# A change to a kernel

A Trainium2 kernel in raw Bass. Each change is traced through the code before it is run; then its result is given, and at the end why.

## The inputs

From the reference program:

~~~python
D_MODEL = 1024
BATCH = 1
SEQ = 256
DEPTH = 1
SSD_INNER = D_MODEL
SSD_HEAD_DIM = 64
SSD_HEADS = SSD_INNER // SSD_HEAD_DIM
SSD_GROUPS = 4
SSD_STATE = 128
SSD_CHUNK = 128
SSD_CONV = 4
SSD_BC = SSD_GROUPS * SSD_STATE
SSD_CONV_CH = SSD_INNER + 2 * SSD_BC
DT_MIN = 0.001
DT_MAX = 0.1
ATT_HEAD_DIM = 64
ATT_HEADS = D_MODEL // 128
ATT_INNER = ATT_HEADS * ATT_HEAD_DIM
Q_BLOCK = 128
N_GROUPS = 4
EXPERTS_PER_GROUP = 4
N_EXPERTS = N_GROUPS * EXPERTS_PER_GROUP
TOP_K = 2
EXPERT_FF = D_MODEL // 2
IN_SIZES = (SSD_INNER, SSD_CONV_CH, SSD_HEADS, ATT_INNER, ATT_INNER, ATT_INNER, ATT_HEADS, D_MODEL, D_MODEL)
N_IN = sum(IN_SIZES)
N_MOD = 6
DEEPNORM_ALPHA = (2 * DEPTH) ** 0.25
DEEPNORM_BETA = (8 * DEPTH) ** -0.25
LN_EPS = 1e-5
DEPTH_2 = 2
HEAD_DIM = 64
ROPE_THETA = 10000.0
NORM_EPS = 1e-6
QUERY_BLOCK = 128
N_MEM = 256
SWA_HEADS = 8
SWA_KV_HEADS = 2
SWA_WINDOW = 128
NSA_HEADS = 8
NSA_KV_GROUPS = 2
NSA_CMP_BLOCK = 32
NSA_CMP_STRIDE = 16
NSA_SEL_BLOCK = 64
def setup_inputs(seed=0):
    out = dict(first_inputs(seed))
    for name, value in second_inputs(seed + 1).items():
        if name != "x":
            out[name + "_2"] = value
    return out
def setup_inputs(seed=0):
    import zlib
    import numpy as np
    out = dict(_drawn_inputs(seed))
    spreads = {}
    factors = {'b_mod': 3.553,
     'conv_b': 5.441,
     'd_skip': 3.688,
     'ssd_norm_w': 4.55,
     'b_router_group': 6.046,
     'b_router_expert': 8.0,
     'swa_sinks_2': 3.651,
     'nsa_pe_k_2': 8.0,
     'mla_q_norm_2': 3.851,
     'norm_xattn_2': 3.464}
    for name, (base, spread) in spreads.items():
        noise = np.random.default_rng([zlib.crc32(name.encode()), seed]).standard_normal(out[name].shape)
        drawn = base * np.exp(spread * noise) if base else spread * noise
        out[name] = jnp.asarray(drawn.astype(out[name].dtype))
    for name, factor in factors.items():
        out[name] = (out[name] * factor).astype(out[name].dtype)
    return out
~~~

## The kernel

This version passes the check below. Parts that the changes do not touch are left out, as marked.

~~~python
import itertools
from contextlib import ExitStack
import numpy as np
import concourse.bass as bass
from concourse import mybir
F32 = mybir.dt.float32
F32R = mybir.dt.float32r
I32 = mybir.dt.int32
ALU = mybir.AluOpType
ACT = mybir.ActivationFunctionType
AX_X = mybir.AxisListType.X
P = 128
SEQ = 256
TB = SEQ // P
D = 1024
KD = D // P
HALF = 512
# ... lines 18 to 20 left out
SSD_HEADS, SSD_P, SSD_GROUPS, SSD_N = 16, 64, 4, 128
# ... lines 22 to 29 left out
FF = D // 2
KF = FF // P
# ... lines 32 to 37 left out
LAYERS = 2
HEADS, HD = 8, 64
CMP_BLOCK, CMP_STRIDE = 32, 16
N_CMP = (SEQ - CMP_BLOCK) // CMP_STRIDE + 1
CMP = N_CMP + 1
# ... lines 43 to 53 left out
SLOT = KD * HALF
# ... lines 55 to 57 left out
    def __init__(self, ap, full, free, given=0):
        self.ap, self.full, self.free, self.given = ap, full, free, given
        self.start, self.per, self.uses, self.total = {}, {}, {}, given
# ... lines 61 to 73 left out
    def nth(self, part, name, rnd=0):
        return self.start[part] + rnd * self.per[part] + self.uses[part][rnd if part == "layer" else 0].index(name) + 1
class Steps:
    def __init__(self, eng, sem):
        self.eng, self.sem, self.base, self.n, self.rnd, self.per = eng, sem, 0, 0, 0, 0
    def begin(self, rnd, per):
        self.n, self.rnd, self.per = 0, rnd, per
    def done(self, ins):
        ins.then_inc(self.sem, 1)
        self.n += 1
    def settle(self):
        self.eng.wait_ge(self.sem, self.base + self.rnd * self.per + self.n)
# ... lines 86 to 89 left out
class Named:
    def __init__(self, sem, **parts):
        self.sem, self.parts, self.start, total = sem, {}, {}, 0
# ... lines 93 to 95 left out
        self.total = total
    def at(self, part, name, rnd=0):
        names = self.parts[part]
        if isinstance(names, tuple):
            return self.start[part] + rnd * len(names[0]) + names[rnd].index(name) + 1
        return self.start[part] + rnd * len(names) + names.index(name) + 1
# ... lines 102 to 112 left out
FOX_STEPS = [("fox", pp, qb) for pp in range(2) for qb in range(TB)]
SWA_STEPS = [("swa", pp, qb) for pp in range(2) for qb in range(TB)]
CMP_STEPS = [("cmp", 0, qb) for qb in range(TB)]
SEL_STEPS = [("sel", pp, qb) for pp in range(2) for qb in range(TB)]
WIN_STEPS = [("win", pp, qb) for pp in range(2) for qb in range(TB)]
MLA_STEPS = [("mla", pp, qb) for pp in range(2) for qb in range(TB)]
X_STEPS = [("x", pp, qb) for pp in range(2) for qb in range(TB)]
MIXER_STEPS = SWA_STEPS + SEL_STEPS + CMP_STEPS + WIN_STEPS + MLA_STEPS
LAYER_STEPS = MIXER_STEPS + X_STEPS
# ... lines 122 to 126 left out
    done = sum(GATE_PARTS_AT[:n])
# ... lines 128 to 135 left out
SPLIT_X = [f"{tag}{i}" for tag, n in (("mix", 4), ("oa", 2), ("ob", 2), ("oc", 2), ("mem", 4), ("mg", 4), ("hx", 4), ("ox", 2), ("hf", 4)) for i in range(n)]
# ... lines 137 to 140 left out
def step_tag(step):
    return f"{step[0]}{step[1]}{step[2]}"
def heads_of(step):
    return 2 if step[0] == "x" else 4
def keys_of(step):
    return SEQ if step[2] == 1 or step[0] == "x" else P
# ... lines 147 to 155 left out
    place, at, landed = {}, 0, [0] * SLOTS
# ... lines 157 to 167 left out
    return place
PLACE = place_chunks()
def down_order(l):
# ... lines 171 to 177 stand in the diff
            return ctx.enter_context(nc.sbuf_tensor(name, shape, dt))
        def sem(name):
            return ctx.enter_context(nc.semaphore(name))
# ... lines 181 to 187 left out
        ident = sb("ident", [P, P])
# ... lines 189 to 191 left out
        cmp_mask = sb("cmp_mask", [P, TB, CMP])
# ... lines 193 to 228 left out
        den = sb("den", [P, 4, HEADS])
        rden = sb("rden", [P, 2, HEADS])
        sink_neg = sb("sink_neg", [P, HEADS])
        sink_e = sb("sink_e", [P, 4, HEADS])
# ... lines 233 to 246 left out
        def view(at, *shape):
            n = int(np.prod(shape))
            assert at + n <= ARENA, (at, shape)
            v = arena[:, at:at + n]
            if len(shape) == 2:
                v = v.rearrange("p (a b) -> p a b", b=shape[1])
            elif len(shape) == 3:
                v = v.rearrange("p (a b c) -> p a b c", b=shape[1], c=shape[2])
            return v
        GATES_AT = 12 * D + CONV_TILES * (SEQ + CONV_K - 1) + TB * D
        at = 0
# ... lines 258 to 306 left out
        probs_t = view(at + 2048, 4, 2, P)
# ... lines 308 to 311 left out
        PW = C_G
        at = 0
        proj = view(at, TB, PW)
# ... lines 315 to 326 left out
        merged = view(at, TB, D)
        at += 2048
        kt = view(at, 8, SEQ)
        at += 2048
# ... lines 331 to 337 stand in the diff
        at += 1024
        lat = view(at, TB, MLA_Q + MLA_KV)
        new_v = view(at, TB, HALF)
        at += TB * (MLA_Q + MLA_KV)
# ... lines 342 to 345 left out
        cmp_v = view(at, HEADS, HD)
        at += HEADS * HD
        assert at <= S_AT, (at, S_AT)
        rope_tmp = view(S_AT, 1, 2048)
        kc_twice = view(S_AT + 2048, TB, HALF)
# ... lines 351 to 357 stand in the diff
        mem_t = view(S_AT, KD, SEQ)
        assert at <= ARENA, at
        QT_AT, LAT_AT = TB * PW + TB * 3 * D + 2816, TB * PW + TB * 3 * D + 2816 + 8192
# ... lines 361 to 382 left out
        ROT_AT, KT_AT = QT_AT - 2816, QT_AT + 2048
        o_low = {"a": view_r("oa_low", LAT_AT - 1024, KF, SEQ), "b": view_r("ob_low", SLOT, KF, SEQ), "c": view_r("oc_low", ROT_AT, KF, SEQ)}
        o_high = {"a": view_r("oa_high", ROT_AT + 1024, KF, SEQ), "b": view_r("ob_high", KT_AT, KF, SEQ), "c": view_r("oc_high", KT_AT + 1024, KF, SEQ)}
# ... lines 386 to 393 left out
        G0, G1 = bank("g0", 0, 1), bank("g1", 1, 1)
        S, PT = bank("s", 2, 2), bank("p", 4, 2)
        O, X = bank("o", 6, 1), bank("x", 7, 1)
# ... lines 397 to 447 left out
        x_high = Named(sem("x_high"), layer=(LAYERS, SPLIT_X))
# ... lines 449 to 470 left out
        rows = Named(sem("rows_ready"), first=(1, ["h_left", "h_right", "gy0", "gy1", "mg0", "mg1", "h2_0", "h2_1"]),
                     layer=(LAYERS, ["swa", "nsa", "twice", "lat", "mk", "blk", "hcv", "mla_v", "ob", "mem", "merged"]))
        masked = Named(sem("scores_masked"), first=(1, [step_tag(s) for s in FOX_STEPS]), layer=(LAYERS, [step_tag(s) for s in LAYER_STEPS]))
        probs = Named(sem("probs_ready"), first=(1, [step_tag(s) for s in FOX_STEPS]), layer=(LAYERS, [step_tag(s) for s in LAYER_STEPS]))
# ... lines 475 to 480 stand in the diff
        used = {}
        def chunk(eng, part, name, rnd=0):
            slot, count, per = PLACE[part, name]
# ... lines 484 to 489 left out
        def gate_number(name, q, rnd):
            return len(GATE_PARTS) * rnd + GATE_PARTS.index((name, q)) + 1
# ... lines 492 to 497 left out
        def _(pe):
            def claim(b, name, rnd=0):
                v = b.turn(name, rnd)
                if not (isinstance(v, int) and v == 0):
                    pe.wait_ge(b.free, v)
# ... lines 503 to 509 left out
            def turned(part, tag, n, rnd=0, first=None):
                for r in range(max(0, n - 2) if first is None else first, n):
                    b = (X, O)[r % 2]
                    pe.wait_ge(b.free, b.nth(part, f"{tag}{r}", rnd))
            def turn_rows(tag, pieces, rnd=0, size=P, ready={}, first=0):
                for r in range(2 * first, len(pieces), 2):
                    if r // 2 in ready:
                        pe.wait_ge(*ready[r // 2])
                    b = (X, O)[r // 2 % 2]
                    claim(b, f"{tag}{r // 2}", rnd)
                    for i, piece in enumerate(pieces[r:r + 2]):
                        for tb in range(TB):
                            ins = pe.transpose(b.ap[0:size, i * SEQ + tb * P:i * SEQ + (tb + 1) * P], piece(tb), ident[:, :])
                    ins.then_inc(b.full, 1)
# ... lines 524 to 567 left out
            def score_step(part, step, q, kk, rnd=0):
                kind, pp, qb = step
# ... lines 570 to 582 left out
            def turn_probs(part, step, rnd=0):
                tag, kbs = step_tag(step), keys_of(step) // P
# ... lines 585 to 592 left out
            def output_step(part, step, v, rnd=0, width=HD):
                tag, kbs = step_tag(step), keys_of(step) // P
                claim(O, tag, rnd)
                pe.wait_ge(PT.free, PT.nth(part, tag, rnd))
                for i in range(heads_of(step)):
                    for b in range(kbs):
                        ins = pe.matmul(O.ap[:, i * width:(i + 1) * width], probs_t[:, i, b, :], v(step, i, b),
                                        start=b == 0, stop=b == kbs - 1)
                ins.then_inc(O.full, 1)
# ... lines 602 to 683 left out
                pe.wait_ge(rows.sem, rows.at("first", ("h_left", "h_right")[half]))
# ... lines 685 to 709 left out
                pe.wait_ge(low_ready.sem, low_ready.at("first", "xbc0"))
# ... lines 711 to 724 left out
            pe.wait_ge(low_ready.sem, low_ready.at("first", "xbc0a"))
# ... lines 726 to 804 left out
                pe.wait_ge(rows.sem, rows.at("first", f"gy{tb}"))
                turn_block("gy", tb, lambda k: ssd_y[:, tb, k * P:(k + 1) * P])
            def mg_block(tb):
                pe.wait_ge(rows.sem, rows.at("first", f"mg{tb}"))
# ... lines 809 to 838 left out
                pe.wait_ge(rows.sem, rows.at("first", f"h2_{tb}"))
# ... lines 840 to 966 left out
                    pe.wait_ge(x_ready.sem, x_ready.at("layer", f"ffn{r // 2}", l - 1))
# ... lines 968 to 974 left out
            for l in range(LAYERS):
# ... lines 976 to 1002 left out
                pe.wait_ge(low_ready.sem, low_ready.at("layer", "g0a", l))
                w = keys(high_of("g0", l), KD, HALF), keys(ring_r[:, PLACE["layer", "g0"][0], :], KD, HALF)
                product_rows("layer", "g0", "g0", (mix_high, mix_low), w, KD, 0, HALF, l,
                             midway=lambda: pe.wait_ge(low_ready.sem, low_ready.at("layer", "g0", l)))
                pe.wait_ge(rows.sem, rows.at("layer", "lat", l))
# ... lines 1008 to 1018 left out
                pe.wait_ge(rows.sem, rows.at("layer", "twice", l))
                turn_rows("nsc", [pair(kc_twice, 0, i) for i in range(4)], l)
                pe.wait_ge(rows.sem, rows.at("layer", "swa", l))
# ... lines 1022 to 1037 left out
                def mixer_scores(n):
                    step = MIXER_STEPS[n]
                    kind, pp, qb = step
                    if kind == "cmp":
                        claim(S, step_tag(step), l)
                        for pr, f in itertools.product(range(4), range(2)):
                            ins = pe.matmul(S.ap[:, f * HALF + pr * CMP:f * HALF + (pr + 1) * CMP], kt[f * HD:(f + 1) * HD, 4 + pr, qb * P:(qb + 1) * P],
                                            cmp_k[f * HD:(f + 1) * HD, f * CMP:(f + 1) * CMP], start=True, stop=True)
                        ins.then_inc(S.full, 1)
                    elif kind in ("sel", "win"):
                        at_k = 2 + (kind == "win")
                        score_step("layer", step, qt[:, 4:8, :], kt[:, at_k:at_k + 1, :], l)
                    else:
                        score_step("layer", step, qt, kt, l)
                def mixer_turn(n):
                    step = MIXER_STEPS[n]
# ... lines 1054 to 1074 stand in the diff
                turn_rows("nsq", [pair(nsa_q, 0, i) for i in range(4)]
                          + [lambda tb: nsa_k[:, tb, 0:P], lambda tb: nsa_k[:, tb, P:2 * P]], l)
                mixer_scores(1)
                for n in range(len(MIXER_STEPS)):
# ... lines 1079 to 1081 left out
                    if n + 2 == len(SWA_STEPS):
                        turned("layer", "nsq", 3, l)
                    if n + 2 == FIRST_CMP:
                        turned("layer", "nsr", 2, l)
                        pe.wait_ge(X.free, X.nth("layer", "cmpkv", l))
                    if n + 2 == FIRST_MLA:
                        pe.wait_ge(rows.sem, rows.at("layer", "mla_v", l))
                        turn_rows("mq", [lambda tb, h=h: mla_q[:, tb, h * MLA_QK:(h + 1) * MLA_QK] for h in range(HEADS)], l, MLA_QK)
# ... lines 1090 to 1093 left out
                    if n == AT_CMPH:
                        w = ring[:, PLACE["layer", "cmp"][0], 0:2 * 16 * HD].rearrange("p (v j n) -> p v j n", v=2, j=16)
                        chunk(pe, "layer", "cmp", l)
                        pe.wait_ge(rows.sem, rows.at("layer", "blk", l))
                        claim(X, "cmph", l)
                        for v in range(2):
                            for j in range(16):
                                ins = pe.matmul(X.ap[0:HD, v * 2 * CMP:(v + 1) * 2 * CMP], w[:, v, j, :], cmp_blk[:, v, j, :], start=j == 0, stop=j == 15)
                        ins.then_inc(X.full, 1)
                        used["layer", "cmp"] = (X, "cmph")
                    if n == AT_CMPKV:
                        pe.wait_ge(rows.sem, rows.at("layer", "hcv", l))
                        claim(X, "cmpkv", l)
                        pe.matmul(X.ap[:, 0:2 * CMP], w2_k[:, :, :].rearrange("p a b -> p (a b)"),
                                  cmp_h[:, 2, :, :].rearrange("p g n -> p (g n)"), start=True, stop=True)
                        pe.matmul(X.ap[:, 64:64 + HD], cmp_hv[:, :, :, :].rearrange("p g h n -> p (g h n)"), w2_v[:, :], start=True, stop=True)\
                            .then_inc(X.full, 1)
                    if n == 0:
                        gate_part("g1", 0, [1])
# ... lines 1113 to 1124 stand in the diff
                    turn_rows("mg", [lambda tb, k=k: merged[:, tb, k * P:(k + 1) * P] for k in range(4 * r + 4)], l, first=2 * r)
                def query_half(r):
# ... lines 1127 to 1138 stand in the diff
                product_rows("layer", "brc", "brc1", (o_high["c"], o_low["c"]), w, KF, HALF, HALF, l)
                turned("layer", "mem", 4, l)
                def merged_ready():
                    pe.wait_ge(rows.sem, rows.at("layer", "merged", l))
# ... lines 1143 to 1145 left out
                turned("layer", "mg", 2, l, 0)
                product_rows("layer", "out0", "out0", (mg_high, h_low), split_chunk("out0", KD, HALF, l), KD, 0, HALF, l,
                             midway=lambda: turned("layer", "mg", 4, l))
# ... lines 1149 to 1169 left out
                queries(1, 0, KD).then_inc(G0.full, 1)
                queries(2, KD // 2, KD)
                pe.wait_ge(G0.free, G0.nth("layer", "xq", l))
                score_step("layer", X_STEPS[0], qt, kt, l)
                queries(3, 0, KD).then_inc(G1.full, 1)
# ... lines 1175 to 1180 left out
                pe.wait_ge(G1.free, G1.nth("layer", "xq", l))
                score_step("layer", X_STEPS[2], qt, kt, l)
                pe.wait_ge(G0.free, G0.nth("layer", "memv", l))
# ... lines 1184 to 1188 left out
                pe.wait_ge(O.free, O.nth("layer", step_tag(X_STEPS[1]), l))
# ... lines 1190 to 1208 left out
                pe.wait_ge(O.free, O.nth("layer", step_tag(X_STEPS[-1]), l))
# ... lines 1210 to 1239 left out
                pe.wait_ge(rstd_ready.sem, rstd_ready.at("layer", "ffn", l))
# ... lines 1241 to 1404 left out
            sync.wait_ge(rows.sem, rows.at("first", "h2_1"))
# ... lines 1406 to 1498 left out
                pool.wait_ge(var_ready.sem, var_ready.at("first", name))
# ... lines 1500 to 1508 left out
        def _(act):
# ... lines 1510 to 1528 left out
            def take(part, name, dst, func=ACT.Copy, scale=1.0, rnd=0, only=range(2)):
                for i in only:
# ... lines 1531 to 1533 left out
                    src = b.ap[:, 0:d.free_size()]
                    if len(d.shape) == 3:
                        src = src.rearrange("p (a n) -> p a n", n=d.shape[2])
                    elif len(d.shape) == 4:
                        src = src.rearrange("p (a b n) -> p a b n", b=d.shape[2], n=d.shape[3])
# ... lines 1539 to 1549 left out
            def turned_high(tag, tiles, dst, rnd, gains=None, start=0):
                for k in range(start, tiles):
                    b, i = (X, O)[k // 2 % 2], k % 2
                    if i == 0:
                        act.wait_ge(b.full, b.nth("layer", f"{tag}{k // 2}", rnd))
                    if gains is not None:
                        ins = act.activation(dst[:, k, :], b.ap[:, i * SEQ:(i + 1) * SEQ], ACT.Copy, scale=gains[:, k:k + 1])
                    elif i == 1:
                        ins = act.activation(dst[:, k - 1:k + 1, :], b.ap[:, :].rearrange("p (k n) -> p k n", n=SEQ), ACT.Copy)
                    if i == 1:
                        ins.then_inc(x_high.sem, 1)
# ... lines 1561 to 1719 left out
            for l in range(LAYERS):
                def done(tag):
                    b = banks_of("layer", tag)[1]
                    return b.full, b.nth("layer", tag, l)
# ... lines 1724 to 1732 left out
                    act.wait_ge(x_ready.sem, x_ready.at("layer", "ffn1", l - 1))
# ... lines 1734 to 1737 left out
                act.wait_ge(rstd_ready.sem, rstd_ready.at("layer", "mix", l))
# ... lines 1739 to 1760 left out
                act.wait_ge(var_ready.sem, var_ready.at("layer", "qn", l))
                square_rows("layer", "kvn", lambda tb: proj[:, tb, C_KV:C_KR], lambda tb: lat[:, tb, MLA_Q:], l)
                act.activation(branch_g[:, :, :], proj[:, :, C_BG:C_QA], ACT.Tanh, scale=0.5).then_inc(bg_tanhed, 1)
# ... lines 1764 to 1767 left out
                def make_gate_high(name, q):
                    slot, count, per = PLACE["layer", name]
                    act.wait_ge(landed[slot], count + l * per)
                    if name != "g1":
                        before = f"g{int(name[1:]) - 1}"
                        if q == KD // 2 - 1:
                            act.wait_ge(G1.full, G1.nth("layer", before, l))
                        else:
                            act.wait_ge(gate_used, (KD // 2 - 1) * (5 * l + int(name[1:]) - 2) + q + 1)
                    act.activation(gate_high_w[q], gate_piece(name, q, ring), ACT.Copy).then_inc(gate_high, 1)
# ... lines 1778 to 1780 left out
                for i in range(2):
                    for tb, b in enumerate(G):
# ... lines 1783 to 1786 left out
                        act.activation(new_v[:, tb, i * SEQ:(i + 1) * SEQ].rearrange("p (h d) -> p h d", d=HD), kv[:, :, HD:], ACT.Copy).then_inc(b.free, 1)
                        if i == 0:
                            if tb == 1:
                                act.wait_ge(rows.sem, rows.at("layer", "swa", l))
# ... lines 1791 to 1800 left out
                def mixer_exp(n):
# ... lines 1802 to 1805 left out
                    act.wait_ge(masked.sem, masked.at("layer", step_tag(step), l))
                    act.activation(scores[:, n % 2, 0, 0:P], scores[:, n % 2, 0, 0:P], ACT.Exp, scale=-1.0).then_inc(probs.sem, 1)
                mixer_exp(0)
                for n, step in enumerate(MIXER_STEPS):
                    if n + 1 < len(MIXER_STEPS):
                        mixer_exp(n + 1)
                    act.wait_ge(PT.full, PT.nth("layer", step_tag(step), l))
                    if step[0] == "cmp":
                        act.activation(probs_t[:, 0, 0, :], PT.ap[:, 0:P], ACT.Copy).then_inc(PT.free, 1)
# ... lines 1815 to 1821 left out
                    if n == AT_CMPH:
                        act.wait_ge(X.full, X.nth("layer", "cmph", l))
                        act.activation(cmp_h[:, 0:2].rearrange("p v g n -> p (v g n)"), X.ap[0:HD, 0:4 * CMP], ACT.Tanh, scale=0.5).then_inc(cmp_tanhed, 1)
# ... lines 1825 to 1828 left out
                    if n + 2 < len(MIXER_STEPS):
                        for part in gate_parts(n + 2):
                            make_gate_high(*part)
                    if n == FIRST_MLA:
                        act.wait_ge(rows.sem, rows.at("layer", "mla_v", l))
                        make_high("bra", l)
# ... lines 1835 to 1841 stand in the diff
                square_rows("layer", "mem", lambda tb: mem_rows[:, tb, :], lambda tb: mem_t[:, :, :].rearrange("p k n -> p (k n)")[:, tb * D:(tb + 1) * D], l)
                turned_high("mem", KD // 2, mem_high, l, g_col[:, G_MEM:])
                make_high("memk", l, done("brb1"))
                turned_high("mem", KD, mem_high, l, g_col[:, G_MEM:], KD // 2)
                make_high("out0", l, done("brc1"))
                for half in range(2):
                    take("layer", "memk", lambda j: kt[:, 2 * j:2 * j + 2, :], rnd=l, only=[half])
                    turned_high("mg", (half + 1) * KD // 2, mg_high, l, start=half * KD // 2)
                make_high("out1", l, done("memk"))
                make_high("xq", l, done("out0"))
                turned_high("hx", KD, hx_high, l, g_col[:, G_XATTN:])
# ... lines 1853 to 1858 left out
                act.wait_ge(squares.sem, squares.at("layer", "xattn", l))
# ... lines 1860 to 1870 left out
                if l + 1 == LAYERS:
                    act.dma_start(x_gain[:, :], t["norm_final_2"].rearrange("(a n) -> a n", a=1).broadcast_to([P, D])).then_inc(in_ln, 16)
                square_rows("layer", "ffn", lambda tb: x_rows[:, tb, :], lambda tb: h_rows[:, tb, :], l)
                act.wait_ge(X.full, X.nth("layer", "root", l))
                act.activation(root_row[:, 0, :], X.ap[:, 0:SEQ], ACT.Copy).then_inc(X.free, 1)
                def hidden_high(c):
                    act.wait_ge(G1.free, G1.nth("layer", f"gu{c}", l))
                    act.activation(ff_high[:, 2 * c:2 * c + 2, :], ff_t[:, 2 * c:2 * c + 2, :], ACT.Copy).then_inc(ff_high_ready, 1)
                for c in range(KFF // 2):
                    act.wait_ge(G0.free, G0.nth("layer", f"gu{c}", l))
# ... lines 1881 to 1893 left out
                act.wait_ge(x_ready.sem, x_ready.at("layer", f"ffn{tb}", LAYERS - 1))
                act.activation(h_rows[:, tb, :], x_rows[:, tb, :], ACT.Square, accum_out=square_sum[:, tb:tb + 1]).then_inc(squares.sem, 1)
        @block.vector
        def _(dve):
            st = Steps(dve, dve_steps)
            def over(v, n):
                return v.unsqueeze(2).broadcast_to([v.shape[0], v.shape[1], n])
            def across(v, n):
                return v.unsqueeze(1).broadcast_to([v.shape[0], n, v.shape[1]])
            def gain_turned(part, tag, tiles, dst, gains, rnd=0):
                for r in range((tiles + 1) // 2):
                    b, n = (X, O)[r % 2], min(2, tiles - 2 * r)
                    dve.wait_ge(b.full, b.nth(part, f"{tag}{r}", rnd))
                    dve.tensor_tensor(dst[:, 2 * r:2 * r + n, :], b.ap[:, 0:n * SEQ].rearrange("p (k n) -> p k n", n=SEQ),
                                      over(gains[:, 2 * r:2 * r + n], SEQ), ALU.mult).then_inc(b.free, 1)
            def turned_low(tag, tiles, dst, high, rnd, gains=None, start=0):
                for k in range(start, tiles):
                    b, i = (X, O)[k // 2 % 2], k % 2
                    if i == 0:
                        dve.wait_ge(x_high.sem, x_high.at("layer", f"{tag}{k // 2}", rnd))
                    if gains is not None:
                        ins = dve.scalar_tensor_tensor(dst[:, k, :], b.ap[:, i * SEQ:(i + 1) * SEQ], gains[:, k:k + 1],
                                                       high[:, k, :].bitcast(F32), ALU.mult, ALU.subtract)
                    elif i == 1:
                        ins = dve.tensor_tensor(dst[:, k - 1:k + 1, :], b.ap[:, :].rearrange("p (k n) -> p k n", n=SEQ),
                                                high[:, k - 1:k + 1, :].bitcast(F32), ALU.subtract)
                    if i == 1:
                        ins.then_inc(b.free, 1)
            def make_low(name, part="layer", rnd=0):
                n, slot = chunk_size(name), PLACE[part, name][0]
                dve.wait_ge(high_ready.sem, high_ready.at(part, *in_round(name, rnd)))
                dve.tensor_tensor(ring_r[:, slot, 0:n], ring[:, slot, 0:n], high_of(name, rnd)[:, 0:n].bitcast(F32), ALU.subtract).then_inc(low_ready.sem, 1)
# ... lines 1926 to 1950 left out
            def mask_step(part, step, rnd=0):
                kind, pp, qb = step
# ... lines 1953 to 1980 left out
            def finish_step(part, step, dst, rnd=0, gate=None, width=HD, first=False):
                tag = step_tag(step)
                n = masked.parts[part].index(tag)
                nh = heads_of(step)
                total, inv = den[:, n % 4, 0:nh], rden[:, n % 2, 0:nh]
                dve.wait_ge(probs.sem, probs.at(part, tag, rnd))
                if step[0] == "swa":
                    st.done(dve.tensor_tensor(total, total, sink_e[:, n % 4, 4:8], ALU.add))
                    st.settle()
                st.done(dve.reciprocal(inv, total))
                st.settle()
                if gate is not None:
                    inv4 = inv.rearrange("p (f r) -> p f r", f=2)
                    st.done(dve.tensor_tensor(inv4, inv4, gate, ALU.mult))
                    st.settle()
                dve.wait_ge(O.full, O.nth(part, tag, rnd))
                o4 = O.ap[:, 0:nh * width].rearrange("p (i d) -> p i d", d=width)
                if gate is None or first:
                    if len(dst.shape) == 4:
                        o4 = o4.rearrange("p (f r) d -> p f r d", f=2)
                        w = over(inv, width).rearrange("p (f r) d -> p f r d", f=2)
                    else:
                        w = over(inv, width)
                    dve.tensor_tensor(dst, o4, w, ALU.mult).then_inc(O.free, 1)
                    return None
                dve.tensor_tensor(o_tmp[:, :, :], o4, over(inv, width), ALU.mult).then_inc(O.free, 1)
                dve.wait_ge(O.free, O.nth(part, tag, rnd))
                return dve.tensor_tensor(dst, dst, o_tmp[:, :, :].rearrange("p (f r) d -> p f r d", f=2), ALU.add)
# ... lines 2009 to 2025 left out
            def crossed(o):
                return lambda s: o[:, s[2], :].rearrange("p (f a r d) -> p f a r d", f=2, a=2, d=HD)[:, :, s[1], :, :]
# ... lines 2028 to 2031 left out
            def add_modulation(i, ks=range(KD)):
# ... lines 2033 to 2037 left out
                w, total = keys(place, KD, HALF), mod_cols(i)
# ... lines 2039 to 2053 left out
            def take_modulation(i):
# ... lines 2055 to 2057 left out
                dst, src = mod_cols(i), b.ap[:, 0:HALF]
                if i // 2 == 4:
                    dst, src = by_group(dst), in_groups(src)
# ... lines 2061 to 2085 left out
                dve.wait_ge(rows.sem, rows.at("first", name))
# ... lines 2087 to 2095 left out
                dve.wait_ge(high_ready.sem, high_ready.at("first", name))
# ... lines 2097 to 2209 left out
            for pp, b in enumerate((S, PT)):
                sums = b.ap[:, :].rearrange("p (i n) -> p i n", n=SEQ)
# ... lines 2212 to 2236 left out
            for r in range(4):
# ... lines 2238 to 2240 left out
                src = b.ap[:, :].rearrange("p (h d) -> p h d", d=SSD_P)
# ... lines 2242 to 2266 left out
                dve.wait_ge(squares.sem, squares.at("first", f"gy{tb}"))
                dve.tensor_scalar(var_in[:, one_tb], square_sum[:, one_tb], 1.0 / D, LN_EPS, ALU.mult, ALU.add).then_inc(var_ready.sem, 1)
                dve.wait_ge(rstd_ready.sem, rstd_ready.at("first", f"gy{tb}"))
# ... lines 2270 to 2332 left out
                dve.wait_ge(rstd_ready.sem, rstd_ready.at("first", f"ln1_{tb}"))
# ... lines 2334 to 2342 left out
                dve.wait_ge(rstd_ready.sem, rstd_ready.at("first", f"h2_{tb}"))
# ... lines 2344 to 2541 left out
            for l in range(LAYERS):
                if l:
                    mix_low_half(l, 1)
                dve.wait_ge(squares.sem, squares.at("layer", "mix", l))
                dve.tensor_scalar(var_in[:, :], square_sum[:, :], 1.0 / D, RMS_EPS, ALU.mult, ALU.add).then_inc(var_ready.sem, 1)
                dve.wait_ge(rstd_ready.sem, rstd_ready.at("layer", "mix", l))
# ... lines 2548 to 2580 left out
                dve.wait_ge(rows.sem, rows.at("layer", "swa", l))
                rope([(by_head(nsa_q[:, tb, :]), by_head(proj[:, tb, C_BQ:C_KC]), tb) for tb in range(TB)]
                     + [(by_head(nsa_k[:, tb, 0:P]), by_head(proj[:, tb, C_KS:C_VS]), tb) for tb in range(TB)]
                     + [(by_head(nsa_k[:, tb, P:]), by_head(proj[:, tb, C_KW:C_VW]), tb) for tb in range(TB)], hh, cos64, sin64).then_inc(rows.sem, 1)
# ... lines 2585 to 2587 left out
                ins.then_inc(rows.sem, 1)
                for half, name in enumerate(("g0a", "g0")):
                    slot, part = PLACE["layer", "g0"][0], slice(half * SLOT // 2, (half + 1) * SLOT // 2)
                    dve.wait_ge(high_ready.sem, high_ready.at("layer", name, l))
                    dve.tensor_tensor(ring_r[:, slot, part], ring[:, slot, part], high_of("g0", l)[:, part].bitcast(F32), ALU.subtract).then_inc(low_ready.sem, 1)
                st.done(rms_rows("layer", "qn", MLA_Q, RMS_EPS, lambda tb: proj[:, tb, C_QA:C_KV], lambda tb: lat[:, tb, 0:MLA_Q], l))
                rms_rows("layer", "kvn", MLA_KV, RMS_EPS, lambda tb: proj[:, tb, C_KV:C_KR], lambda tb: lat[:, tb, MLA_Q:], l).then_inc(rows.sem, 1)
# ... lines 2595 to 2597 left out
                def make_gate_low(name, q):
                    dve.wait_ge(gate_high, gate_number(name, q, l))
                    dve.tensor_tensor(gate_piece(name, q, ring_r), gate_piece(name, q, ring), gate_high_w[q].bitcast(F32), ALU.subtract).then_inc(gate_low, 1)
# ... lines 2601 to 2606 left out
                dve.wait_ge(rows.sem, rows.at("layer", "nsa", l))
# ... lines 2608 to 2619 left out
                ins.then_inc(rows.sem, 1)
                def make_blocks():
# ... lines 2622 to 2624 left out
                    for v in range(2):
                        for half in range(2):
                            lanes = slice(HD * half, HD * half + HD)
                            for hi in range(2):
                                src = kc_t[lanes, v, :, 16 * hi:16 * hi + SEQ].rearrange("p g (n j a) -> p j g n a", j=8, a=2)[:, :, :, :, half]
# ... lines 2630 to 2634 left out
                    ins.then_inc(rows.sem, 1)
                def gate_blocks():
                    dve.wait_ge(cmp_tanhed, l + 1)
                    dve.scalar_tensor_tensor(cmp_h[:, 2:4].rearrange("p v g n -> p (v g n)"), cmp_h[:, 0:2].rearrange("p v g n -> p (v g n)"), 1.0,
                                             X.ap[0:HD, 0:4 * CMP], ALU.add, ALU.mult).then_inc(X.free, 1)
                    dve.wait_ge(X.free, X.nth("layer", "cmph", l))
                    dve.tensor_copy(cmp_hv[:, :, :, :], cmp_h[:, 3].unsqueeze(2).broadcast_to([HD, 2, HEADS // 2, CMP])).then_inc(rows.sem, 1)
                def take_blocks():
                    dve.wait_ge(X.full, X.nth("layer", "cmpkv", l))
                    st.done(dve.tensor_copy(cmp_k[:, :], X.ap[:, 0:2 * CMP]))
                    dve.tensor_tensor(cmp_v[:, :, :], across(X.ap[:, 64:64 + HD], HEADS), over(head_of[:, :], HD), ALU.mult).then_inc(X.free, 1)
                def block_scores(n):
                    return scores[:, n % 2, 0, 0:P].rearrange("p (h n) -> p h n", n=CMP)
                def mask_blocks(n, step):
# ... lines 2649 to 2662 left out
                    dve.tensor_tensor(s8, s8, over(neg_max[:, n % 2, :], CMP), ALU.subtract).then_inc(masked.sem, 1)
                def total_blocks(n, step):
                    dve.wait_ge(probs.sem, probs.at("layer", step_tag(step), l))
                    st.done(dve.tensor_reduce(den[:, n % 4, :], block_scores(n), AX_X, ALU.add))
                    st.settle()
                    st.done(dve.tensor_scalar(den[:, n % 4, :], den[:, n % 4, :], 0.5, None, ALU.max))
                    st.settle()
                    st.done(dve.reciprocal(rden[:, n % 2, :], den[:, n % 4, :]))
                    st.settle()
# ... lines 2672 to 2684 stand in the diff
                    step = MIXER_STEPS[n]
                    if step[0] == "cmp":
                        mask_blocks(n, step)
                    else:
# ... lines 2689 to 2714 stand in the diff
                    if n + 2 < len(MIXER_STEPS):
                        for part in gate_parts(n + 2):
                            make_gate_low(*part)
                    if n == 3:
                        for r, b in ((1, O), (2, X)):
                            dve.wait_ge(b.free, b.nth("layer", f"nsq{r}", l))
                        dve.tensor_copy(mla_v, new_v).then_inc(rows.sem, 1)
# ... lines 2722 to 2724 left out
                        gate_blocks()
                    if n == AT_CMPKV:
                        take_blocks()
# ... lines 2728 to 2734 stand in the diff
                        for tb, b in enumerate(banks_of("layer", f"br{name}{half}")):
                            m = merged[:, tb, half * HALF:(half + 1) * HALF]
                            g = gate_t[:, tb, j * D + half * HALF:j * D + (half + 1) * HALF]
# ... lines 2738 to 2746 left out
                    if j == 0:
                        make_low("brc", rnd=l)
                        rms_rows("layer", "mem", D, RMS_EPS, lambda tb: mem_rows[:, tb, :], lambda tb: mem_rows[:, tb, :], l).then_inc(rows.sem, 1)
# ... lines 2750 to 2753 left out
                ins.then_inc(rows.sem, 1)
# ... lines 2755 to 2767 left out
                dve.wait_ge(squares.sem, squares.at("layer", "xattn", l))
                dve.tensor_scalar(var_in[:, :], square_sum[:, :], 1.0 / D, RMS_EPS, ALU.mult, ALU.add).then_inc(var_ready.sem, 1)
                dve.wait_ge(rstd_ready.sem, rstd_ready.at("layer", "xattn", l))
# ... lines 2771 to 2784 left out
                dve.wait_ge(squares.sem, squares.at("layer", "ffn", l))
                dve.tensor_scalar(var_in[:, :], square_sum[:, :], 1.0 / D, RMS_EPS, ALU.mult, ALU.add).then_inc(var_ready.sem, 1)
                dve.wait_ge(rstd_ready.sem, rstd_ready.at("layer", "ffn", l))
                st.done(dve.tensor_scalar(ffn_scale[:, :], rstd[:, :], 0.5, None, ALU.mult))
                make_low("gu1", rnd=l)
                def hidden_low(c):
                    v = ff_t[:, 2 * c:2 * c + 2, :]
                    dve.wait_ge(ff_high_ready, l * (KFF // 2) + c + 1)
                    dve.tensor_tensor(ff_low[:, 2 * c:2 * c + 2, :], v, ff_high[:, 2 * c:2 * c + 2, :].bitcast(F32), ALU.subtract).then_inc(ff_low_ready, 1)
                for c in range(KFF // 2):
                    if c == 0:
                        dve.wait_ge(X.free, X.nth("layer", "root", l))
                    dve.wait_ge(G0.full, G0.nth("layer", f"gu{c}", l))
                    dve.tensor_tensor(ff_tmp[:, 4 + c % 2, :].rearrange("p (k n) -> p k n", n=SEQ), G0.ap[:, :].rearrange("p (k n) -> p k n", n=SEQ),
                                      across(root_row[:, 0, :], 2), ALU.mult).then_inc(G0.free, 1)
                    dve.wait_ge(gate_tanhed, l * (KFF // 2) + c + 1)
                    dve.scalar_tensor_tensor(ff_tmp[:, 2 + c % 2, :], ff_tmp[:, c % 2, :], 1.0, ff_tmp[:, 4 + c % 2, :], ALU.add, ALU.mult).then_inc(gated, 1)
                    dve.wait_ge(G1.full, G1.nth("layer", f"gu{c}", l))
                    dve.wait_ge(gated, l * (KFF // 2) + c + 1)
                    dve.tensor_tensor(ff_t[:, 2 * c:2 * c + 2, :].rearrange("p k n -> p (k n)"), ff_tmp[:, 2 + c % 2, :], G1.ap[:, :], ALU.mult)\
                        .then_inc(G1.free, 1)
# ... lines 2806 to 2877 left out
~~~

## The check

Each version is built for the chip and then run in the instruction-level simulator with its race detector on. The run must end, and the outputs must be finite and agree with the reference within bounds. A version can fail by a data race, a semaphore race, a deadlock, NaN or inf, wrong values, a read of memory that it has not written, or a refusal by the build. The simulator fills memory that was never written with NaN and refuses most reads of bytes that still belong to an earlier tile.

## Change 1, to the kernel above

~~~diff
--- before.py
+++ after.py
@@ -171,7 +171,7 @@
     if l + 1 < LAYERS:
         return [(half, tb) for half in range(2) for tb in range(TB)]
     return [(half, tb) for tb in range(TB) for half in range(2)]
-LAYER_USES = {"G0": 34, "G1": 33, "S": 29, "P": 30, "O": 45, "X": 30}
+LAYER_USES = {"G0": 34, "G1": 33, "S": 29, "P": 30, "O": 42, "X": 27}
 def two_blocks(nc, t, out):
     with ExitStack() as ctx, nc.allow_non_contiguous_dma(reason="small vectors turned onto partitions"):
         def sb(name, shape, dt=F32):
@@ -331,7 +331,8 @@
         kc_t = arena[:, at + 1024:at + 1024 + 4 * 272].rearrange("p (v g n) -> p v g n", v=2, g=2)
         cmp_blk = arena[:, at + 2112:at + 3136].rearrange("p (v j n) -> p v j n", v=2, j=16)
         cmp_tmp = arena[:, at + 3136:at + 3136 + HALF].rearrange("p (h d) -> p h d", d=HD)
-        o_a, o_b, o_c = (view(at + 1024 * i, TB, HALF) for i in range(3))
+        o_a = view(at, TB, HALF)
+        heads_t = {name: view(at + 1024 * i, KF, SEQ) for i, name in enumerate("abc")}
         lat_t = view(at + 1024, 5, SEQ)
         at += 3072
         o_t = view(at, KF, SEQ)
@@ -351,7 +352,7 @@
         ff_tmp = view(S_AT, 6, HALF)
         root_row = view(S_AT + 6 * HALF, 1, SEQ)
         at = S_AT + 3072
-        o_tmp = view(at, 4, HD)
+        o_tmp = view(at, 2, P)
         at += 256
         mla_v = rot[:, 0, 0:1024].rearrange("p (t n) -> p t n", t=TB)
         mem_rows = h_rows
@@ -475,6 +476,8 @@
         in_layer, in_mem = sem("in_layer"), sem("in_mem")
         mod_parts = sem("mod_parts")
         g_col_ready, last_used = sem("g_col_ready"), sem("last_used")
+        inverse_ready, blocks_scaled, heads_low_ready = sem("inverse_ready"), sem("blocks_scaled"), sem("heads_low_ready")
+        WEIGHED = [step for step in MIXER_STEPS if step[0] != "cmp"]
         bg_tanhed, cmp_tanhed = sem("bg_tanhed"), sem("cmp_tanhed")
         last_rows, out_ready = sem("last_rows"), sem("out_ready")
         dve_steps, act_steps, pool_steps = sem("vector_steps"), sem("scalar_steps"), sem("gpsimd_steps")
@@ -1054,21 +1057,39 @@
                     if step[0] != "cmp":
                         turn_probs("layer", step, l)
                         return
-                    pe.wait_ge(probs.sem, probs.at("layer", step_tag(step), l))
+                    pe.wait_ge(blocks_scaled, len(CMP_STEPS) * l + CMP_STEPS.index(step) + 1)
                     claim(PT, step_tag(step), l)
                     pe.transpose(PT.ap[:, 0:P], scores[:, n % 2, 0, 0:P], ident[:, :]).then_inc(PT.full, 1)
+                def turned_output(step, v):
+                    tag, kbs = step_tag(step), keys_of(step) // P
+                    claim(O, tag, l)
+                    pe.wait_ge(PT.free, PT.nth("layer", tag, l))
+                    for c in range(2):
+                        for b in range(kbs):
+                            for half in range(2):
+                                pe.matmul(O.ap[half * HD:(half + 1) * HD, c * P:(c + 1) * P], v(2 * c + half, b), probs_t[:, 2 * c + half, b, :],
+                                          start=b == 0, stop=b == kbs - 1)
+                    pe.wait_ge(inverse_ready, len(WEIGHED) * l + WEIGHED.index(step) + 1)
+                    inverse = rden[:, MIXER_STEPS.index(step) % 2, 0:4]
+                    for i in range(4):
+                        half, c = i % 2, 2 + i // 2
+                        ins = pe.matmul(O.ap[half * HD:(half + 1) * HD, c * P:(c + 1) * P], inverse[:, i:i + 1].broadcast_to([P, HD]), ident[:, :],
+                                        start=True, stop=True)
+                    ins.then_inc(O.full, 1)
                 def mixer_output(n):
                     step = MIXER_STEPS[n]
                     if step[0] == "cmp":
                         claim(O, step_tag(step), l)
                         pe.wait_ge(PT.free, PT.nth("layer", step_tag(step), l))
-                        pe.matmul(O.ap[:, :], probs_t[:, 0, 0, :], cmp_v[:, :, :].rearrange("p h d -> p (h d)"), start=True, stop=True)\
-                            .then_inc(O.full, 1)
+                        v = cmp_v[:, :, :].rearrange("p h d -> p (h d)")
+                        for c in range(KF):
+                            ins = pe.matmul(O.ap[:, c * P:(c + 1) * P], v[:, c * P:(c + 1) * P], probs_t[:, 0, 0, :], start=True, stop=True)
+                        ins.then_inc(O.full, 1)
                     elif step[0] == "mla":
-                        output_step("layer", step, lambda s, i, b: mla_v[:, b, (4 * s[1] + i) * HD:(4 * s[1] + i + 1) * HD], l)
+                        turned_output(step, lambda i, b: mla_v[:, b, (4 * step[1] + i) * HD:(4 * step[1] + i + 1) * HD])
                     else:
                         at_v = {"swa": C_AV, "sel": C_VS, "win": C_VW}[step[0]]
-                        output_step("layer", step, lambda s, i, b: proj[:, b, at_v + HD * (i // 2):at_v + HD * (i // 2 + 1)], l)
+                        turned_output(step, lambda i, b: proj[:, b, at_v + HD * (i // 2):at_v + HD * (i // 2 + 1)])
                 mixer_scores(0)
                 pe.wait_ge(rows.sem, rows.at("layer", "nsa", l))
                 turn_rows("nsr", [pair(proj, C_BQ, i) for i in range(4)], l)
@@ -1113,12 +1134,6 @@
                     for part in gate_parts(n)[n == 0:]:
                         gate_part(*part)
                     mixer_output(n)
-                for name, src in (("a", o_a), ("b", o_b), ("c", o_c)):
-                    if name == "b":
-                        pe.wait_ge(rows.sem, rows.at("layer", "ob", l))
-                    else:
-                        pe.wait_ge(O.free, O.nth("layer", step_tag((SWA_STEPS if name == "a" else MLA_STEPS)[-1]), l))
-                    turn_rows(f"o{name}", [lambda tb, k=k, s=src: s[:, tb, k * P:(k + 1) * P] for k in range(KF)], l)
                 def mem_half(r):
                     turn_rows("mem", [lambda tb, k=k: mem_rows[:, tb, k * P:(k + 1) * P] for k in range(4 * r + 4)], l, first=2 * r)
                 def merged_half(r):
@@ -1127,12 +1142,12 @@
                     for b in banks_of("layer", f"out{r}"):
                         pe.wait_ge(b.free, b.nth("layer", f"out{r}", l))
                     turn_rows("hx", [lambda tb, k=k: x_rows[:, tb, k * P:(k + 1) * P] for k in range(4 * r + 4)], l, first=2 * r)
-                for name in "ab":
-                    turned("layer", f"o{name}", 2, l)
+                for i, name in enumerate("ab"):
+                    pe.wait_ge(heads_low_ready, 6 * l + 2 * i + 2)
                     product_wide("layer", f"br{name}", (o_high[name], o_low[name]), l)
                 pe.wait_ge(rows.sem, rows.at("layer", "mem", l))
                 mem_half(0)
-                turned("layer", "oc", 2, l)
+                pe.wait_ge(heads_low_ready, 6 * l + 6)
                 w = split_chunk("brc", KF, D, l)
                 product_rows("layer", "brc", "brc0", (o_high["c"], o_low["c"]), w, KF, 0, HALF, l, last=False)
                 mem_half(1)
@@ -1835,7 +1850,12 @@
                 act.wait_ge(O.full, O.nth("layer", step_tag(MLA_STEPS[-1]), l))
                 act.dma_start(mem_rows[:, :, :], t["mem_2"][0].rearrange("(b p) n -> p b n", p=P)).then_inc(in_mem, 16)
                 for name in "abc":
-                    turned_high(f"o{name}", KF, o_high[name], l)
+                    if name == "b":
+                        act.wait_ge(rows.sem, rows.at("layer", "ob", l))
+                    else:
+                        act.wait_ge(O.free, O.nth("layer", step_tag((SWA_STEPS if name == "a" else MLA_STEPS)[-1]), l))
+                    for r in range(2):
+                        act.activation(o_high[name][:, 2 * r:2 * r + 2, :], heads_t[name][:, 2 * r:2 * r + 2, :], ACT.Copy).then_inc(x_high.sem, 1)
                 make_high("brb", l)
                 make_high("brc", l, done("bra1"))
                 act.wait_ge(in_mem, 16 + l * 16)
@@ -2672,13 +2692,32 @@
                     g0 = branch_g[:, step[2], :].rearrange("p (h b) -> p h b", b=3)[:, :, 0]
                     st.done(dve.tensor_tensor(rden[:, n % 2, :], rden[:, n % 2, :], g0, ALU.mult))
                     st.settle()
+                    dve.tensor_tensor(block_scores(n), block_scores(n), over(rden[:, n % 2, :], CMP), ALU.mult).then_inc(blocks_scaled, 1)
+                def block_of(step, chunks):
+                    return heads_t["b" if step[0] in ("sel", "cmp", "win") else "a" if step[0] == "swa" else "c"][:, chunks, step[2] * P:(step[2] + 1) * P]
                 def finish_blocks(n, step):
-                    tag, o = step_tag(step), o_b[:, step[2], :].rearrange("p (h d) -> p h d", d=HD)
+                    tag, o = step_tag(step), block_of(step, slice(0, KF))
+                    dve.wait_ge(O.free, O.nth("layer", step_tag(MIXER_STEPS[n - 1]), l))
                     dve.wait_ge(O.full, O.nth("layer", tag, l))
-                    dve.tensor_tensor(cmp_tmp, O.ap[:, :].rearrange("p (h d) -> p h d", d=HD), over(rden[:, n % 2, :], HD), ALU.mult).then_inc(O.free, 1)
+                    dve.tensor_tensor(o, o, O.ap[:, :].rearrange("p (c q) -> p c q", q=P), ALU.add).then_inc(O.free, 1)
                     dve.wait_ge(O.free, O.nth("layer", tag, l))
-                    st.done(dve.tensor_tensor(o, o, cmp_tmp, ALU.add))
-                    st.settle()
+                def mixer_inverse(n):
+                    step = MIXER_STEPS[n]
+                    if step[0] == "cmp":
+                        total_blocks(n, step)
+                        return
+                    total, inv = den[:, n % 4, 0:4], rden[:, n % 2, 0:4]
+                    dve.wait_ge(probs.sem, probs.at("layer", step_tag(step), l))
+                    if step[0] == "swa":
+                        st.done(dve.tensor_tensor(total, total, sink_e[:, n % 4, 4:8], ALU.add))
+                        st.settle()
+                    ins = dve.reciprocal(inv, total)
+                    if step[0] in ("sel", "win"):
+                        st.done(ins)
+                        st.settle()
+                        inv4 = inv.rearrange("p (f r) -> p f r", f=2)
+                        ins = dve.tensor_tensor(inv4, inv4, branch(1 + (step[0] == "win"), step), ALU.mult)
+                    ins.then_inc(inverse_ready, 1)
                 def branch(i, s):
                     return branch_g[:, s[2], :].rearrange("p (f a r b) -> p f a r b", f=2, a=2, b=3)[:, :, s[1], :, i]
                 def mixer_mask(n):
@@ -2689,26 +2728,30 @@
                         mask_step("layer", step, l)
                 def mixer_finish(n):
                     step = MIXER_STEPS[n]
-                    if step[0] == "swa":
-                        finish_step("layer", step, crossed(o_a)(step), l)
-                    elif step[0] == "sel":
-                        finish_step("layer", step, crossed(o_b)(step), l, branch(1, step), first=True)
-                    elif step[0] == "cmp":
+                    if step[0] == "cmp":
                         finish_blocks(n, step)
-                    elif step[0] == "win":
-                        ins = finish_step("layer", step, crossed(o_b)(step), l, branch(2, step))
-                        if step == WIN_STEPS[-1]:
-                            ins.then_inc(rows.sem, 1)
-                        else:
-                            st.done(ins)
-                            st.settle()
+                        return
+                    pp = step[1]
+                    out_t = block_of(step, slice(2 * pp, 2 * pp + 2) if step[0] == "mla" else slice(pp, KF, 2))
+                    dve.wait_ge(O.full, O.nth("layer", step_tag(step), l))
+                    sums, weight = (O.ap[:, i * SEQ:(i + 1) * SEQ].rearrange("p (c q) -> p c q", q=P) for i in range(2))
+                    st.done(dve.tensor_copy(o_tmp[:, :, :], weight))
+                    st.settle()
+                    if step[0] != "win":
+                        dve.tensor_tensor(out_t, sums, o_tmp[:, :, :], ALU.mult).then_inc(O.free, 1)
+                        return
+                    dve.tensor_tensor(o_tmp[:, :, :], sums, o_tmp[:, :, :], ALU.mult).then_inc(O.free, 1)
+                    dve.wait_ge(O.free, O.nth("layer", step_tag(step), l))
+                    ins = dve.tensor_tensor(out_t, out_t, o_tmp[:, :, :], ALU.add)
+                    if step == WIN_STEPS[-1]:
+                        ins.then_inc(rows.sem, 1)
                     else:
-                        finish_step("layer", step, o_c[:, step[2], step[1] * SEQ:(step[1] + 1) * SEQ].rearrange("p (i d) -> p i d", d=HD), l)
+                        st.done(ins)
+                        st.settle()
                 mixer_mask(0)
                 mixer_mask(1)
                 for n, step in enumerate(MIXER_STEPS):
-                    if step[0] == "cmp":
-                        total_blocks(n, step)
+                    mixer_inverse(n)
                     if n + 2 < len(MIXER_STEPS):
                         mixer_mask(n + 2)
                     mixer_finish(n)
@@ -2728,7 +2771,10 @@
                     if n == FIRST_MLA + 1:
                         make_low("bra", rnd=l)
                 for name in "abc":
-                    turned_low(f"o{name}", KF, o_low[name], o_high[name], l)
+                    for r in range(2):
+                        dve.wait_ge(x_high.sem, x_high.at("layer", f"o{name}{r}", l))
+                        dve.tensor_tensor(o_low[name][:, 2 * r:2 * r + 2, :], heads_t[name][:, 2 * r:2 * r + 2, :],
+                                          o_high[name][:, 2 * r:2 * r + 2, :].bitcast(F32), ALU.subtract).then_inc(heads_low_ready, 1)
                 make_low("brb", rnd=l)
                 for j, name in enumerate("abc"):
                     for half in range(2):
~~~

### Trace

1. Hunks in order.
- `LAYER_USES`: O 45→42, X 30→27.
- `o_a, o_b, o_c` give way to `heads_t[a|b|c]`, each [P, 4, 256] at `at + 1024*i`; `o_a` stays.
- `o_tmp` goes from [4, 64] to [2, 128], the same 256 words.
- New semaphores `inverse_ready`, `blocks_scaled`, `heads_low_ready`; list `WEIGHED`.
- PE: the cmp transpose waits on `blocks_scaled`; `turned_output` writes bank O transposed and adds four weight matmuls; the cmp output becomes four matmuls.
- PE: the `turn_rows("o…")` loop is removed; `turned` waits become `heads_low_ready` waits.
- ACT: `o_high` is copied from `heads_t`.
- DVE: `total_blocks` scales the scores; `finish_blocks`, `mixer_inverse` and `mixer_finish` are new or rewritten; `o_low` is made from `heads_t`.

2. Counts. Removed turns: oa0, ob0, oc0 on X and oa1, ob1, oc1 on O, three each, matching 30→27 and 45→42. The use lists behind `nth` and `turn` are left out. `x_high` still gets 2 increments per name, as `SPLIT_X` lists. `heads_low_ready` gets 6 per layer: waits 2, 4, 6 for l=0, then 8, 10, 12. MIXER_STEPS: swa n=0..3, sel 4..7, cmp 8..9, win 10..13, mla 14..17. `WEIGHED` has 16 entries, and `inverse_ready` gets one increment per non-cmp step. Each new semaphore has DVE as its only incrementer. The counts agree.

3. Deadlock? DVE runs `mixer_inverse(n)`, `mixer_mask(n+2)`, `mixer_finish(n)`. The inverse needs only `probs(n)`, which `turn_probs(n)` needed already, and it precedes the mask. For cmp n=8, ACT issues `mixer_exp(8)` before waiting on `PT.full(7)`; DVE `total_blocks(8)` follows `mixer_finish(7)`. The order of `mixer_turn` and `mixer_output` lies in lines 1079 to 1081, left out. If turn(8) came before output(7), PE would wait on `blocks_scaled` 1 while DVE waits on `O.full(7)`. The printed lines do not show that order.

4. Accumulation flags in `turned_output`. For qb=1, `kbs` = 2; the order is c0: (b0,h0) start, (b0,h1) start, (b1,h0), (b1,h1); then c1 likewise. The Trainium skill, "PSUM — Partial Sum Buffer", says a start clears the bits of the whole bank only on the quadrants the matmul writes. Half 0 is partitions 0..63, half 1 is 64..127, so the two open groups do not share a quadrant. The c1 start comes after c0 has finished, and clears bits, not data. The weight matmuls at columns 256..511 are single groups. No partial sum is overwritten. All matmuls have K=128, so the warning about different row tiles in one bank does not apply.

5. Operands and layout. `lhsT` = `v(...)` [128 keys, 64], `rhs` = `probs_t[:, i, b, :]` [128, 128], output [64, 128] at partition 0 or 64. The weight matmul has `inverse[:, i:i + 1].broadcast_to([P, HD])` as stationary operand with step 0; out[m, q] = inv[q, i]. On step 0 there the Trainium skill does not say. Head i=2c+half has f=c, r=half. The old column was f·256 + pp·128 + r·64, so chunk 2f+pp, partition r·64+d; `slice(pp, KF, 2)` gives chunks pp, pp+2. For mla head 4pp+i lands in chunk 2pp+c, matching `slice(2*pp, 2*pp+2)`. For cmp, chunk c is `v[:, c*P:(c+1)*P]` transposed, with the scale moved onto the scores. The layout agrees.

6. `rden` slot reuse. PE reads slot n%2 before `O.full(n)`. DVE rewrites it in `mixer_inverse(n+2)`, after `dve.wait_ge(O.full, ...)` in `mixer_finish(n)`. That wait closes it. In `total_blocks` the scaling follows `st.settle()`, and the later rewrite of the slot follows `O.full`, which follows PE's wait on `blocks_scaled`.

7. `o_tmp`, which now is written in every non-cmp step. `mixer_finish(n)` for swa, sel and mla:
`st.done(dve.tensor_copy(o_tmp[:, :, :], weight))`, `st.settle()`, then `dve.tensor_tensor(out_t, sums, o_tmp, ALU.mult).then_inc(O.free, 1)`. Is the copy of step n+1 ordered behind that read? It follows `dve.wait_ge(O.full, nth(n+1))`; PE increments that after `claim(O, tag, l)`, which waits on `O.free` from the multiply of step n. Chain closed for n=0..7 and 14..17. For win n=10..12: the add that reads `o_tmp` is followed by `st.done(ins)`, `st.settle()`. Closed.

8. The last win step, n=13. `ins = dve.tensor_tensor(out_t, out_t, o_tmp, ALU.add)` reads `o_tmp` and gets only `ins.then_inc(rows.sem, 1)` ("ob"); no settle follows. `O.free(13)` was incremented by the multiply before the add, so `O.free(13)` alone does not cover the add. In the old code the mla steps took the `gate is None` branch and never wrote `o_tmp`; now `mixer_finish(14)` writes it with the copy. The question is whether a wait between them covers the add.

9. Between the add and the copy DVE runs `mixer_inverse(14)`: wait on `probs(14)`, then `reciprocal` with `inverse_ready` increment 13 (+16l). The copy waits on `O.full(14)`, which PE gives after `pe.wait_ge(inverse_ready, ...)`. So the copy follows the completion of a DVE instruction issued after the add. `mixer_mask(16)` also lies between; the body of the `mask_step` it calls is left out. The Trainium skill, "VectorE: DVE Perf Modes", records that a semaphore or one intervening DVE op removes the same-engine stale read after a write; the pair here is a write after a read. Here a later DVE instruction has completed and been waited on through PE. The suspicion of step 8 does not lead to a failure on the printed lines.

10. Bank O readers. DVE's copy and multiply each take one PSUM input. ACT does not touch O. `finish_blocks(8)` waits on `O.free(7)` before reading `heads_t["b"]`; sel steps 4..7 cover chunks (0,2),(1,3) for both query blocks, so every byte is written first. The win adds follow the `O.free` wait at the end of `finish_blocks`.

11. Waits lost with the removed loop. The three PE waits ("ob", `O.free` of swa11 and mla11) move to ACT. PE loses nothing for O and X, since `claim` remains. Previously `turned_high("oa")` came after PE's wait on `O.free(swa11)` and output 17; ACT now waits `O.full(mla11)` first, so all PE reads of kt, probs and `mla_v` are complete before `o_high` overwrites ROT and KT. The DVE finish of n=17 touches `heads_t["c"]`, `o_tmp` and O only, none under `o_high["a"]` at ROT_AT+1024. `o_low` writes wait on `x_high`. `heads_t` reuses the bytes of the old `o_*` with the same writers and steps, although qb=0 now reaches into both halves of the 1024 words. `lat_t` under "b" and "c" is turned and used before `mixer_scores(0)`; `kc_t` and `cmp_blk` offsets depend on a left-out base, and "b" was fully written by n=5 before as well, against n=6/7 now; "a" is touched in its upper half at n=0 rather than n=1.

12. Weighing. Counts, flags, layout and slot reuse close. The riskiest new access is the copy into `o_tmp` at n=14 after the unsettled add at n=13; it is closed by `pe.wait_ge(inverse_ready, ...)` ahead of `O.full`. Open points are the step-0 stationary operand and the unprinted PE loop order. No printed line forces a fault, so the forecast is a pass.

Verdict before the run: it passes the check (chance of passing: 62 in 100).

### Result

The version passed the check. It also gave the right result on a Trainium2 chip.

## Why change 1 passed

A near version failed with a data race:

~~~text
PsumBankConflict: PSUM bank conflict (core 0): PE WRITE(ps_o) and the earlier DVE READ(ps_o) both use PSUM bank 6, partitions 0-31, and nothing orders them: the earlier instruction is DVE instruction #680 and engine PE is only synchronized with DVE instructions through #675.
Prior Instruction I-12275 : DVE TensorCopy wait:S[weight_ready]>=1 out=[dt.float32@arena_set+30768:[[31100, 128], [1, 256]]] in=[dt.float32@ps_o_set+256:[[512, 128], [1, 256]]]  update:S[vector_steps]++1
[cut]
~~~

From that version to this one (the hunks that bear on the fault; one other is left out):

~~~diff
--- before.py
+++ after.py
@@ -1065,4 +1064,10 @@
                     tag, kbs = step_tag(step), keys_of(step) // P
                     claim(O, tag, l)
+                    pe.wait_ge(PT.free, PT.nth("layer", tag, l))
+                    for c in range(2):
+                        for b in range(kbs):
+                            for half in range(2):
+                                pe.matmul(O.ap[half * HD:(half + 1) * HD, c * P:(c + 1) * P], v(2 * c + half, b), probs_t[:, 2 * c + half, b, :],
+                                          start=b == 0, stop=b == kbs - 1)
                     pe.wait_ge(inverse_ready, len(WEIGHED) * l + WEIGHED.index(step) + 1)
                     inverse = rden[:, MIXER_STEPS.index(step) % 2, 0:4]
@@ -1071,11 +1076,4 @@
                         ins = pe.matmul(O.ap[half * HD:(half + 1) * HD, c * P:(c + 1) * P], inverse[:, i:i + 1].broadcast_to([P, HD]), ident[:, :],
                                         start=True, stop=True)
-                    ins.then_inc(weight_ready, 1)
-                    pe.wait_ge(PT.free, PT.nth("layer", tag, l))
-                    for c in range(2):
-                        for b in range(kbs):
-                            for half in range(2):
-                                ins = pe.matmul(O.ap[half * HD:(half + 1) * HD, c * P:(c + 1) * P], v(2 * c + half, b), probs_t[:, 2 * c + half, b, :],
-                                                start=b == 0, stop=b == kbs - 1)
                     ins.then_inc(O.full, 1)
                 def mixer_output(n):
@@ -2736,9 +2734,8 @@
                     pp = step[1]
                     out_t = block_of(step, slice(2 * pp, 2 * pp + 2) if step[0] == "mla" else slice(pp, KF, 2))
-                    dve.wait_ge(weight_ready, len(WEIGHED) * l + WEIGHED.index(step) + 1)
+                    dve.wait_ge(O.full, O.nth("layer", step_tag(step), l))
                     sums, weight = (O.ap[:, i * SEQ:(i + 1) * SEQ].rearrange("p (c q) -> p c q", q=P) for i in range(2))
                     st.done(dve.tensor_copy(o_tmp[:, :, :], weight))
                     st.settle()
-                    dve.wait_ge(O.full, O.nth("layer", step_tag(step), l))
                     if step[0] != "win":
                         dve.tensor_tensor(out_t, sums, o_tmp[:, :, :], ALU.mult).then_inc(O.free, 1)
~~~

The change puts two products into one bank. `O` is `bank("o", 6, 1)`; `turned_output` writes the sums to columns 0..255 and the weights to columns 256..511. The rule comes from the Trainium skill, "PSUM — Partial Sum Buffer": two engines on one bank and quadrant collide even at different columns, so the guard goes by bank, not address. The message agrees.

Here `ins.then_inc(O.full, 1)` sits on the last weight matmul, which is the last matmul of the step, and the same page states that matmuls complete in program order. `dve.wait_ge(O.full, ...)` precedes `dve.tensor_copy(o_tmp[:, :, :], weight)`. PE re-enters the bank only through `claim(O, tag, l)`, behind the `O.free` increment on the multiply, DVE's last read of O.

The near version issued the weight matmuls first with `ins.then_inc(weight_ready, 1)`, and DVE started the copy on that semaphore. I-12275 is that copy: `wait:S[weight_ready]>=1`, reading `ps_o_set+256`, 256 columns, in the first step. PE went on to the sums matmuls behind `PT.free` alone, with no wait covering the copy. The message cuts the PE instruction; it is likely the first sums matmul, partitions 0..63, columns 0..127. The columns are disjoint, yet bank 6, partitions 0-31, is shared. The page measures such a pair as a collision error with wrong reads; the near version on a chip: not run.

The trace in hindsight. The trace never asked the deciding question outright: whether DVE reads bank O while PE still writes it. Steps 6 and 7 quote the closing lines (`O.full` after the weight matmuls, `claim(O, ...)` behind `O.free`) but for `rden` and `o_tmp`; on bank O step 10 checked only for ACT and double PSUM inputs. Two steps hold false sentences, neither of which bears on the result. Step 10's "ACT does not touch O" is false as written: `turned_high` reads O for mem, mg and hx. Step 11 is false that "b" was fully written by n=5 before: in both versions each sel step writes 256 of its 1024 words, so it is full only at n=7. Step 11's "left-out base" also cancels out, since `kc_t`, `cmp_blk` and `heads_t` are set from one `at` in adjacent lines. The result settles the step-0 stationary operand (built, right on the chip) and the deadlock doubt of step 3. The `o_tmp` doubt of steps 8 and 9 raised no race. Steps 2, 3 and 11 rested on left-out lines; step 11's claim about `lat_t`, `kc_t` and `cmp_blk` was partly a guess.

To carry over. When a change packs two matmul results into different columns of one PSUM bank, check that the reader's first wait is on the last matmul into that bank and quadrant, not only on the matmul that wrote the columns it reads, or that a wait covering the read stands before PE's next matmul there.
